# A change to a kernel

A Trainium2 kernel in Tile. Each change is traced through the code before it is run; then its result is given, and at the end why.

## The inputs

From the reference program:

~~~python
D_MODEL = 1024
BATCH = 1
SEQ = 512
DEPTH = 1
D_RNN = 1280
RNN_BLOCKS = 10
RNN_BW = D_RNN // RNN_BLOCKS
CONV_W = 4
LRU_C = 8.0
N_HEADS = 8
HEAD_DIM = 128
D_ATT = N_HEADS * HEAD_DIM
KV_RANK = 256
IDX_HEADS = 8
IDX_DIM = 64
TOPK_MAX = 256
Q_BLOCK = 128
IDX_SCALE = IDX_DIM ** -0.5 * IDX_HEADS ** -0.5
ATT_SCALE = HEAD_DIM ** -0.5
N_GROUPS = 4
EXP_PER_GROUP = 8
N_EXPERTS = N_GROUPS * EXP_PER_GROUP
TOP_K_INNER = 2
D_EXPERT = 512
MOE_BLOCK = 128
N_BRANCH = 2
EPS = 1e-6
SPLITS = (D_RNN, D_RNN, D_ATT, KV_RANK, IDX_HEADS * IDX_DIM, IDX_DIM, IDX_HEADS, N_BRANCH * D_MODEL)
D_IN = sum(SPLITS)
DEPTH_2 = 2
GRID_W = 64
NA_HEADS = 8
NA_HEAD_DIM = 64
NA_WIDTH = NA_HEADS * NA_HEAD_DIM
NA_WIN_ROWS = 8
NA_WIN_COLS = 16
NA_COL_BLOCK = NA_WIN_COLS
NA_KEY_COL_BLOCK = 2 * NA_WIN_COLS
DIFF_HEADS = 4
DIFF_HEAD_DIM = 64
DIFF_QK_WIDTH = DIFF_HEADS * 2 * DIFF_HEAD_DIM
DIFF_V_WIDTH = DIFF_HEADS * 2 * DIFF_HEAD_DIM
MLA_HEADS = 8
MLA_NOPE_DIM = 64
MLA_V_DIM = 64
def setup_inputs(seed=0):
    out = dict(first_inputs(seed))
    for name, value in second_inputs(seed + 1).items():
        if name != "x":
            out[name + "_2"] = value
    return out
def setup_inputs(seed=0):
    import zlib
    import numpy as np
    out = dict(_drawn_inputs(seed))
    spreads = {}
    factors = {'b_mod': 3.206,
     'norm1_g': 5.235,
     'conv_b': 6.79,
     'b_rg_a': 8.0,
     'b_rg_x': 8.0,
     'kv_norm_g': 8.0,
     'norm2_g': 7.306,
     'b_group': 7.373,
     'b_expert': 8.0,
     'final_g': 5.48,
     'b_gate_2': 8.0,
     'na_rpb_2': 8.0,
     'diff_lambda_2': 6.224,
     'diff_subln_g_2': 8.0,
     'mla_q_norm_g_2': 8.0,
     'mla_kv_norm_g_2': 8.0,
     'w_mla_qb_2': 5.013,
     'w_mla_kvb_2': 2.988}
    for name, (base, spread) in spreads.items():
        noise = np.random.default_rng([zlib.crc32(name.encode()), seed]).standard_normal(out[name].shape)
        drawn = base * np.exp(spread * noise) if base else spread * noise
        out[name] = __import__('jax').numpy.asarray(drawn.astype(out[name].dtype))
    for name, factor in factors.items():
        out[name] = (out[name] * factor).astype(out[name].dtype)
    return out
~~~

## The kernel

This version passes the check below. Parts that the changes do not touch are left out, as marked.

~~~python
import math
from contextlib import ExitStack
import numpy as np
import concourse.bass as bass
import concourse.tile as tile
from concourse import mybir
from concourse.bass import ds
F32 = mybir.dt.float32
F32R = mybir.dt.float32r
BF16 = mybir.dt.bfloat16
I32 = mybir.dt.int32
AF = mybir.ActivationFunctionType
OP = mybir.AluOpType
AX = mybir.AxisListType.X
PSUM = bass.MemoryType.PSUM
DRAM = bass.MemoryType.DRAM
T = 512
D = 1024
NEG = -1e30
ALPHA = 4.0 ** 0.25
D_FF = 2816
SHIFT = 20.0
# ... lines 23 to 34 left out
    for i in range(4):
        for q in range(128):
            pos[i, q] = (q % 8) * 64 + 16 * i + q // 8
    for name, rot in (("rope8", 16), ("rope16", 32)):
        half = rot // 2
        inv = np.exp(np.float32(-math.log(500000.0)) * np.arange(half, dtype=np.float32) / np.float32(half)).astype(np.float32)
        ang = (pos[:, :, None] * inv[None, None, :]).astype(np.float32)
        cs = np.stack([np.cos(ang), np.sin(ang)], 0).astype(np.float32)
        c[name] = np.ascontiguousarray(cs.transpose(2, 0, 1, 3))
    m = np.zeros((128, 4, 32), np.float32)
    for n in range(4):
        ks = min(max(16 * n - 8, 0), 32)
        for q in range(128):
            qc = 16 * n + q // 8
            ws = min(max(qc - 8, 0), 48)
            kc = ks + np.arange(32)
            m[q, n] = np.where((kc >= ws) & (kc < ws + 16), 0.0, NEG)
    c["colmask"] = m
    return c
def build(ctx, tc, I, out, dbg=None):
    nc = tc.nc
    V, S, G, PE = nc.vector, nc.scalar, nc.gpsimd, nc.tensor
    cp = ctx.enter_context(tc.tile_pool(name="cp", bufs=1))
    sb = ctx.enter_context(tc.tile_pool(name="sb", bufs=1))
    pp = ctx.enter_context(tc.tile_pool(name="pp", bufs=1, space=PSUM))
    dr = ctx.enter_context(tc.tile_pool(name="dr", bufs=1, space=DRAM))
    load = nc.sync.dma_start
    NB = dict(PG=24, PT=6, SG=5, SA=9, RAW=3, WH=3, WL=3, SM=24)
    uid = [0]
    def t_(shape, dt, tag, name):
        uid[0] += 1
        return sb.tile(shape, dt, tag=tag, bufs=NB[tag], name=f"{name}_{uid[0]}")
    def pg(name, dt=F32R, shape=(128, 2, 512)):
        return t_(list(shape), dt, "PG", name)
    def pt_(name, dt=F32R, shape=(128, 2, 512)):
        return t_(list(shape), dt, "PT", name)
    def weave(*streams):
        live = [[g, n, 0] for g, n in streams]
        while live:
            s = min(live, key=lambda e: e[2] / e[1])
            s[2] += 1
            try:
                next(s[0])
            except StopIteration:
                live.remove(s)
    def pipelined(n, score, out, steps=4):
        late = None
        for h in range(n + 1):
            for i in range(steps):
                if h < n:
                    score(h, i)
                if h:
                    products = out(h - 1, i)
                    rest = late and late()
                    late = products
# ... lines 90 to 94 left out
    def sg(name, w=512, dt=F32):
        return t_([128, w], dt, "SG", name)
    def sa(name, w=512, dt=F32):
        return t_([128, w], dt, "SA", name)
    def sm(name, w, dt=F32):
        return t_([128, w], dt, "SM", name)
    def mmp(name, tag="mm"):
        uid[0] += 1
        return pp.tile([128, 512], F32, tag=tag, bufs=dict(mm=4, tr=3, po=1)[tag], name=f"{name}_{uid[0]}")
    def trp(name):
        return mmp(name, "tr")
    def const(name, shape, dt=F32):
        return cp.tile(list(shape), dt, name=name)
    def f(ap):
        return ap.bitcast(F32)
    def split(hi, lo, src, eng=None):
        S.copy(hi, src)
        (eng or V).tensor_tensor(lo, src, f(hi), OP.subtract)
    def split_sb(hi, lo, src):
        V.tensor_copy(hi, src)
        V.tensor_tensor(lo, src, f(hi), OP.subtract)
    ident = const("ident", [128, 128])
    load(ident, I["k_ident"])
# ... lines 118 to 130 left out
    def columns(specs, tag):
        rows = t_([128, 128], F32, "SG", f"rows{tag}")
        n = 0
        for name, ap, k in specs:
            src = ap.rearrange("(k p) -> k p", p=128) if len(ap.shape) == 1 else \
                ap.rearrange("a (k p) -> (a k) p", p=128)
            nc.scalar.dma_start(rows[n:n + k, :], src)
            n += k
        ps = trp(f"rowst{tag}")
        PE.transpose(ps[:, 0:n], rows[0:n, :], ident[0:n, 0:n])
        cols = const(f"cols{tag}", [128, n])
        V.tensor_copy(cols, ps[:, 0:n])
        n = 0
        for name, ap, k in specs:
            col[name] = cols[:, n:n + k]
            n += k
    columns(R0, "0")
    def rsqrt(v, n):
        y = sm("rsy", n)
        S.activation(y, v, AF.Abs_reciprocal_sqrt)
        t = sm("rst", n)
        V.tensor_tensor(t, y, y, OP.mult)
        V.scalar_tensor_tensor(t, t, -0.5, v, OP.mult, OP.mult)
        V.scalar_tensor_tensor(t, t, 1.5, y, OP.add, OP.mult)
        return t
    def exp_small(out, x, n):
# ... lines 157 to 169 left out
        V.tensor_tensor(out, p, ki.bitcast(F32), OP.mult)
    def bn_part(src, st=None, j=0, k=1):
        if st is None:
            st = sm("bst", 6 * k)
        V.bn_stats(st[:, 6 * j:6 * j + 6], src)
        return st
    def bn_done(st):
        mv = sm("bmv", 2)
        V.bn_aggr(mv, st.rearrange("p (a b) -> p a b", b=6))
        return mv
    def bn(src, n):
        k = -(-n // 512)
        st = None
        for j in range(k):
            st = bn_part(src[:, j * 512:min(n, j * 512 + 512)], st, j, k)
        return bn_done(st)
    def rms_stat(src, n, eps):
        return rms_of(bn(src, n), eps)
    def rms_of(mv, eps):
        v = sm("msq", 1)
        V.scalar_tensor_tensor(v, mv[:, 0:1], mv[:, 0:1], mv[:, 1:2], OP.mult, OP.add)
        V.tensor_scalar(v, v, eps, None, OP.add)
        return rsqrt(v, 1)
    def ln_stat(mv, v):
        r = rsqrt(v, 1)
        nm = sm("bnm", 1)
        V.scalar_tensor_tensor(nm, mv[:, 0:1], -1.0, r, OP.mult, OP.mult)
        return r, nm
    def transposed(tiles, name, evac):
        w = tiles[0].shape[1]
        for k in range(w // 128):
            b = trp(f"{name}{k}")
            for i in range(4):
                PE.transpose(b[:, i * 128:(i + 1) * 128], tiles[i][:, k * 128:(k + 1) * 128], ident)
            evac(k, b)
    def affine_pages(tiles, gcol, bcol, name):
        pages = []
        def ev(k, b):
            s = sg("aff")
            if bcol is None:
                S.activation(s, b, AF.Copy, scale=gcol[:, k:k + 1])
            else:
                S.activation(s, b, AF.Identity, bias=bcol[:, k:k + 1], scale=gcol[:, k:k + 1])
            p = pg(name)
            split_sb(p[:, 0], p[:, 1], s)
            pages.append(p)
        transposed(tiles, name, ev)
        return pages
    def groups(kt, g):
        n = -(-kt // g)
        base, r = divmod(kt, n)
        o, k = [], 0
        for i in range(n):
            w = base + (1 if i < r else 0)
            o.append((k, w))
            k += w
        return o
    def mm3(ps, l, r, start, stop):
        mmk(ps, [(l, r)], start, stop)
    def mmk(ps, pairs, start, stop):
        for n, (l, r) in enumerate(pairs):
            PE.matmul(ps, l[0], r[1], start=start and n == 0, stop=False)
            PE.matmul(ps, l[1], r[0], start=False, stop=False)
        for n, (l, r) in enumerate(pairs):
            PE.matmul(ps, l[0], r[0], start=False, stop=stop and n == len(pairs) - 1)
    def stacked_k(src, name, view=lambda t: t):
        p = pg(name)
        for m in range(2):
            own, other = slice(64 * m, 64 * m + 64), slice(64 - 64 * m, 128 - 64 * m)
            S.copy(view(p[own, m]), src[own])
            V.tensor_tensor(view(p[other, m]), src[own], f(view(p[own, m])), OP.subtract)
        return p
    def stacked_q(src, name, lo=None):
        p = pg(name)
        lo = sa(name, 512, F32R) if lo is None else lo
        for m in range(2):
            own, other = slice(64 * m, 64 * m + 64), slice(64 - 64 * m, 128 - 64 * m)
            S.copy(p[own, m], src[own])
            V.tensor_tensor(lo[own], src[own], f(p[own, m]), OP.subtract)
            G.tensor_copy(p[other, m], f(p[own, m]))
        return p, lo
    def mm_stacked(ps, q, k, m, cols):
        own = slice(64 * m, 64 * m + 64)
        PE.matmul(ps, q[1][own, cols], k[own], start=True, stop=False)
        PE.matmul(ps, q[0][:, m, cols], k, start=False, stop=True)
    class FM:
        def __init__(self, W, xs, base, end, eng=None):
            self.eng = eng
            self.W, self.xs, self.base, self.end = W, xs, base, end
            self.kgs = groups(len(xs), 8)
            self.cur = -1
        def fetch(self, c0):
            gi = (c0 - self.base) // 256
            if gi != self.cur:
                self.cur = gi
                g0 = self.base + gi * 256
                self.g0 = g0
                gw = min(256, self.end - g0)
                self.raws = []
                for k0, g in self.kgs:
                    r = t_([128, g, gw], F32, "RAW", "raw")
                    load(r, self.W[k0 * 128:(k0 + g) * 128, g0:g0 + gw].rearrange("(k p) n -> p k n", p=128))
                    self.raws.append(r)
            return c0 - self.g0
        def early(self, cols, name="fm"):
            o = []
            for fm, c0 in cols:
                o0 = fm.fetch(c0)
                hi = t_([128, 8, 128], F32R, "WH", "wh")
                lo = t_([128, 8, 128], F32R, "WL", "wl")
                split(hi, lo, fm.raws[0][:, :, o0:o0 + 128], fm.eng)
                o.append((mmp(name), hi, lo))
            for tk in (slice(0, 256), slice(256, 512)):
                for ps, hi, lo in o:
                    mmk(ps[:, tk], [((hi[:, k], lo[:, k]), (x[:, 0, tk], x[:, 1, tk])) for k, x in enumerate(self.xs)], True, True)
            return [ps for ps, _, _ in o]
        def tile(self, c0, w=128, name="fm"):
            o = self.fetch(c0)
            ps = mmp(name)
            kt = len(self.xs)
            for (k0, g), raw in zip(self.kgs, self.raws):
                hi = t_([128, g, w], F32R, "WH", "wh")
                lo = t_([128, g, w], F32R, "WL", "wl")
                split(hi, lo, raw[:, :, o:o + w], self.eng)
                xs = self.xs[k0:k0 + g]
                mmk(ps[0:w, :], [((hi[:, k], lo[:, k]), (x[:, 0], x[:, 1])) for k, x in enumerate(xs)],
                    k0 == 0, k0 + g == kt)
            return ps
    class TM:
        def __init__(self, kt, W, c0, n, name="tm", lead=0, tail=0):
            self.kt, self.W, self.c0, self.n, self.name, self.lead, self.tail = kt, W, c0, n, name, lead, tail
            gr = 2048 // n
            raws = [(k, min(gr, kt - k)) for k in range(0, kt, gr)] if n == 512 else groups(kt, gr)
            self.pieces = [(k0, k1, g1) for k0, g in raws for k1, g1 in groups(g, 1024 // n)]
            self.size = dict(raws)
            self.raw = {}
            for p in self.pieces[:lead]:
                self.fetch(p[0])
            self.first = None
        def fetch(self, k0):
            n, g = self.n, self.size[k0]
            if k0 not in self.raw:
                self.raw[k0] = t_([128, g, n], F32, "RAW", "raw")
                load(self.raw[k0], self.W[k0 * 128:(k0 + g) * 128, self.c0:self.c0 + n].rearrange("(k p) n -> p k n", p=128))
            return self.raw[k0]
        def piece(self, p, page=None):
            k0, k1, g1 = p
            raw = self.fetch(k0)
            if page is not None:
                hi, lo = page("wh"), page("wl")
            else:
                hi = t_([128, g1, self.n], F32R, "WH", "wh")
                lo = t_([128, g1, self.n], F32R, "WL", "wl")
            split(hi, lo, raw[:, k1:k1 + g1, :])
            return k0 + k1, g1, hi, lo
        def prepare(self):
            if self.first is None:
                self.first = [self.piece(p) for p in self.pieces[:self.lead]]
            return self
        def run(self, xs, evac, nxt=None):
            n, kt = self.n, self.kt
            pss = [None] * 4
            def products(i, k, g, hi, lo):
                if pss[i] is None:
                    pss[i] = mmp(f"{self.name}{i}")
                tk = slice(i * 128, (i + 1) * 128)
                mmk(pss[i][:, 0:n], [((xs[k + m][:, 0, tk], xs[k + m][:, 1, tk]), (hi[:, m], lo[:, m])) for m in range(g)],
                    k == 0, k + g == kt)
# ... lines 338 to 357 left out
    def dense_tm_g(xs, W, c0, n, evac, name="tm", **k):
        yield from TM(len(xs), W, c0, n, name, **k).run(xs, evac)
    def lagging(gen, later, lag=1):
        for _ in gen:
            while len(later) > lag:
                later.pop(0)()
        while later:
            later.pop(0)()
    def dense_tm(*a, **k):
        for _ in dense_tm_g(*a, **k):
            pass
# ... lines 369 to 380 left out
    for i in range(4):
        sq = t_([128, 1024], F32, "WH", "sq")
        ms = sm("ms", 1)
        S.activation(sq, xt[i], AF.Square, accum_out=ms)
# ... lines 385 to 389 left out
    uT = []
    qps = [mmp("qi") for _ in range(4)]
    PLAN = [(1, 1, 1, 1), (0, 0, 0, 0), (1, 1, 0, 0), (1, 1, 1, 1)]
    def mod_weights(j):
        raws = []
        k0 = 0
        while k0 < 8:
            big = PLAN[j][k0 // 2]
            g = 4 if big else 2
            raw = t_([128, g, 2, 256], F32, "RAW" if big else "PT", "raw")
            for t in range(2):
                load(raw[:, :, t], w_mod[k0 * 128:(k0 + g) * 128, t * 1024 + j * 256:t * 1024 + (j + 1) * 256]
# ... lines 402 to 405 left out
    def index_weights(j):
        raw = pg("qiw", F32)
        load(raw, w_in[j * 256:(j + 1) * 256, 3840:4352].rearrange("(k p) n -> p k n", p=128))
        return raw
    def modulation(j, raws):
        acc = sa("macc")
        a2 = acc.rearrange("p (t n) -> p t n", t=2)
        for k in range(8):
            src = raws[k]
            if k == 0:
                V.tensor_scalar(a2, src, csil[:, 0:1], None, OP.mult)
            else:
                V.scalar_tensor_tensor(a2, src, csil[:, k:k + 1], a2, OP.mult, OP.add)
        return acc
    def modulated_input(j, acc):
        ps = trp("modc")
        for m in range(4):
            PE.matmul(ps[:, m:m + 1], acc[:, m * 128:(m + 1) * 128], ones[:, 0:1], start=True, stop=True)
        c2 = slice(2 * j, 2 * j + 2)
        V.tensor_tensor(modc[:, c2], ps[:, 0:2], col["b_mod"][:, c2], OP.add)
        c8 = slice(8 + 2 * j, 10 + 2 * j)
        V.tensor_tensor(modc[:, c8], ps[:, 2:4], col["b_mod"][:, c8], OP.add)
        V.scalar_tensor_tensor(A1[:, c2], modc[:, c8], 1.0, col["norm1_g"][:, c2], OP.add, OP.mult)
        for k in range(2 * j, 2 * j + 2):
            b = trp("ut")
            for i in range(4):
                PE.transpose(b[:, i * 128:(i + 1) * 128], xt[i][:, k * 128:(k + 1) * 128], ident)
            s = sg("us")
            S.activation(s, b, AF.Identity, bias=modc[:, k:k + 1], scale=A1[:, k:k + 1])
            p = pg("uT")
            split(p[:, 0], p[:, 1], s)
            uT.append(p)
    def index_queries(j, raw):
        hi = t_([128, 2, 512], F32R, "WH", "wh")
        lo = t_([128, 2, 512], F32R, "WL", "wl")
        split(hi, lo, raw, G)
        for m in range(4):
            cs = slice(m * 128, m * 128 + 128)
            mmk(qps[m], [((hi[:, t, cs], lo[:, t, cs]), (uT[2 * j + t][:, 0], uT[2 * j + t][:, 1])) for t in range(2)],
                j == 0, j == 3)
    wm = [mod_weights(0), mod_weights(1)]
    wq, acc = [], []
    for j in range(6):
        if j < 4:
            wq.append(index_weights(j))
            acc.append(modulation(j, wm[j]))
        if j < 2:
            wm.append(mod_weights(j + 2))
        if 0 < j < 5:
            modulated_input(j - 1, acc[j - 1])
        if j > 1:
            index_queries(j - 2, wq[j - 2])
    qiT = []
    for m in range(4):
        if m % 2 == 0:
            ql = pg("qil")
        qiT.append(stacked_q(qps[m], "qiT", ql[:, m % 2]))
    chat = []
    def ev_ckv(i, ps):
        r = rms_stat(ps, 256, 1e-6)
        c = sg("chat", 256)
        S.activation(c, ps, AF.Copy, scale=r)
        chat.append(c)
    dense_tm(uT, w_in, 3584, 256, ev_ckv, "ckv")
    cT = affine_pages(chat, col["kvg"], None, "cT")
    fm = FM(w_in, uT, 4352, 4424)
    ps = fm.tile(4352, 72)
    kif = sg("kif")
    S.copy(kif[0:64], ps[0:64])
    V.tensor_copy(kif[64:128], ps[0:64])
    wif = sg("wif")
    V.tensor_copy(wif[0:8], ps[64:72])
    kiT = stacked_k(kif, "kiT")
    ps = trp("wit")
    for i in range(4):
        PE.transpose(ps[:, i * 8:(i + 1) * 8], wif[0:8, i * 128:(i + 1) * 128], ident[0:8, 0:8])
    wi = const("wi", [128, 32])
    V.tensor_scalar(wi, ps[:, 0:32], 64.0 ** -0.5 * 8.0 ** -0.5, None, OP.mult)
    selp = [pg("selp", F32, (128, 1024)) for _ in range(2)]
    dist = selp[1][:, 512:1024]
    load(dist, I["k_dist"])
    selv = [None, selp[0][:, 0:256], selp[0][:, 256:640], selp[1][:, 0:512]]
    cmask = const("cmask", [128, 128])
    load(cmask, I["k_cmask"])
    sel = [cmask] + selv[1:]
    def index_scores():
        for i in range(1, 4):
            n = 128 * (i + 1)
            a = sel[i]
            for h in range(8):
                ps = trp("idx")
                mm_stacked(ps[:, 0:n], qiT[h // 2], kiT[:, h % 2, 0:n], h % 2, slice(i * 128, (i + 1) * 128))
                rl = sa("rel", n)
                S.activation(rl, ps[:, 0:n], AF.Relu)
                w = wi[:, i * 8 + h:i * 8 + h + 1]
# ... lines 501 to 506 left out
    def top_k(r0, r1):
        for r in range(r0, r1):
            for i in range(1, 4):
                m8 = sm("m8", 8)
                V.max(m8, sel[i])
                V.match_replace(sel[i], m8, sel[i], -3e38)
                yield
        if r1 == 16:
            for i in range(1, 4):
                V.tensor_scalar(sel[i], sel[i], -1e38, NEG, OP.is_gt, OP.mult)
# ... lines 517 to 543 left out
    gate_d = dr.tile([16, 128, 512], F32, name="gate_d")
    gT = []
    def gate(d):
        pga = fma.tile(4424 + 128 * d)
        th = sg("ga")
        S.activation(th, pga, AF.Sigmoid)
        load(gate_d[d], th)
    def rg_first(b, keep):
        wr = sg("rgw", 256).rearrange("p (t n) -> p t n", t=2)
        load(wr[:, 0], I["w_rg_a"][0, b])
        load(wr[:, 1], I["w_rg_x"][0, b])
        w2 = sa("rgh", 512, F32R).rearrange("p (s t n) -> p s t n", s=2, t=2)
        wh, wl = w2[:, 0], w2[:, 1]
        split(wh, wl, wr)
        ps = fmx.tile(128 * b)
        y = sa("xc")
        S.activation(y, ps, AF.Identity, bias=col["conv_b"][:, b:b + 1], scale=col["conv_w"][:, 30 + b:31 + b])
        for k in range(3):
# ... lines 562 to 566 left out
    def rg_gates(b, w2, xc, y, keep):
        wh, wl = w2[:, 0], w2[:, 1]
        pr = trp("rga")
        mm3(pr, (wh[:, 0], wl[:, 0]), (xc[:, 0], xc[:, 1]), True, True)
        pi = trp("rgx")
        mm3(pi, (wh[:, 1], wl[:, 1]), (xc[:, 0], xc[:, 1]), True, True)
        tx = pt_("tx", F32)
        t, gx = tx[:, 0], tx[:, 1]
        S.activation(t, pr, AF.Sigmoid, bias=col["b_rg_a"][:, b:b + 1])
        S.activation(gx, pi, AF.Sigmoid, bias=col["b_rg_x"][:, b:b + 1])
        G.tensor_tensor(gx, gx, y, OP.mult)
        keep.append((b, t, gx))
    def rg_decay(keep):
        ap = pt_("ra", F32)
        for n, (b, t, gx) in enumerate(keep):
# ... lines 582 to 586 left out
            rec = sg("rec")
            V.scalar_tensor_tensor(rec, t, 1.0, a, OP.subtract, OP.mult)
            V.scalar_tensor_tensor(rec, rec, 2.0, a, OP.add, OP.mult)
            V.tensor_scalar(a, rec, 2.0, -1.0, OP.mult, OP.add)
# ... lines 591 to 597 left out
    def rg_last(b, a, u, gx, y):
# ... lines 599 to 604 left out
        ps = fmg.tile(1280 + 128 * b)
        g2 = sg("g2")
        S.activation(g2, ps, AF.Square, scale=math.sqrt(0.044715))
# ... lines 608 to 632 left out
    def chain(*gs):
        for g in gs:
            yield from g
    weave((rg_lru(), 36), (chain(index_scores(), top_k(0, 8)), 50))
    A_d = dr.tile([8, 128, 512], F32, name="A_d")
    fmy = FM(I["w_rnn_out"][0], gT, 0, 1024)
    def branch_a():
        for d in range(8):
            th = sg("ga")
            load(th, gate_d[d])
            pya = fmy.tile(128 * d)
            V.tensor_tensor(th, th, pya, OP.mult)
            load(A_d[d], th)
            yield
    mod_d = dr.tile([4, 1024], F32, name="mod_d")
    def mod_rows(m0, m1):
        for m in range(m0, m1):
            a = pt_("macc", F32, (128, 1024))
            c0 = 2048 + m * 1024
            for k in range(8):
# ... lines 653 to 658 left out
                if k % 2:
                    yield
            for hf in range(2):
                cs = slice(hf * 512, hf * 512 + 512)
                br = sg("bmr", 512)
                load(br[0:1, :], I["b_mod"][:, c0 + hf * 512:c0 + hf * 512 + 512])
                ps = trp("mrow")
                PE.matmul(ps[0:1, :], ones[:, 0:1], a[:, cs], start=True, stop=True)
                V.tensor_tensor(br[0:1, :], br[0:1, :], ps[0:1, :], OP.add)
                if m == 2:
# ... lines 669 to 681 left out
    P_d = dr.tile([16 * 960], F32, name="P_d")
# ... lines 683 to 687 left out
    E_d = dr.tile([8, 16 * 512 + 64], F32, name="E_d")
# ... lines 689 to 694 left out
    Bd = dr.tile([16, 128, 512], F32, name="Bd")
# ... lines 696 to 700 left out
    for l in range(2):
# ... lines 702 to 709 left out
        nlam = const(f"nlam{l}", [128, 1])
        V.tensor_tensor(nlam, ls[:, 1:2], ls[:, 0:1], OP.subtract)
        V.tensor_scalar(nlam, nlam, -lam_inits[l], None, OP.add)
        nlams.append(nlam)
# ... lines 714 to 718 left out
    def queries(h):
        ps = fmq.tile(2560 + 128 * h)
        p = pg("qT")
        split(p[:, 0], p[:, 1], ps)
        qT[h] = p
    def gate_b():
        for d in range(10, 16):
            gate(d)
            yield
    att = []
    kv = {}
    def latent_kv(g):
        raw = t_([128, 2, 2, 256], F32, "RAW", "raw")
        for n, nm in enumerate(("w_uk", "w_uv")):
            load(raw[:, n], I[nm][0].rearrange("(k p) h d -> p k (h d)", p=128)[:, :, g * 256:g * 256 + 256])
        hi = t_([128, 2, 2, 256], F32R, "WH", "wh")
        lo = t_([128, 2, 2, 256], F32R, "WL", "wl")
        split(hi, lo, raw)
        kps, vps = [], []
        for hh in range(2):
            ps = mmp("ak")
            ks = slice(hh * 128, (hh + 1) * 128)
            mmk(ps, [((hi[:, 0, k, ks], lo[:, 0, k, ks]), (cT[k][:, 0], cT[k][:, 1])) for k in range(2)], True, True)
            p = pg("kP")
            split(p[:, 0], p[:, 1], ps)
            kps.append(p)
        for u in range(2):
            ps = mmp("av")
            for m in range(2):
                tk = slice((2 * u + m) * 128, (2 * u + m + 1) * 128)
                mmk(ps[:, m * 256:(m + 1) * 256], [((cT[k][:, 0, tk], cT[k][:, 1, tk]), (hi[:, 1, k], lo[:, 1, k]))
                                                   for k in range(2)], True, True)
            p = pg("vP")
            split(p[:, 0], p[:, 1], ps)
            vps += [p[:, :, 0:256], p[:, :, 256:512]]
        kv[g] = kps, vps
    Pr = {}
    def att_score(h, i):
        if h == 0 and i == 0:
            latent_kv(0)
            queries(0)
        if i == 3 and h < 7:
            queries(h + 1)
        if i == 3 and h % 2 and h < 7:
            latent_kv((h + 1) // 2)
        kP, q = kv[h // 2][0][h % 2], qT[h]
        n = 128 * (i + 1)
        ps = trp("as")
        tk = slice(i * 128, (i + 1) * 128)
        mm3(ps[:, 0:n], (q[:, 0, tk], q[:, 1, tk]), (kP[:, 0, 0:n], kP[:, 1, 0:n]), True, True)
        bm = sa("bm", n)
        V.scalar_tensor_tensor(bm, dist[:, 512 - n:512], 2.0 ** (-(h + 1.0)), sel[i], OP.mult, OP.add)
        V.scalar_tensor_tensor(bm, ps[:, 0:n], 128.0 ** -0.5, bm, OP.mult, OP.add)
        mx = sm("mx", 1)
        V.tensor_reduce(mx, bm, AX, OP.max)
        V.tensor_scalar(mx, mx, -1.0, -SHIFT, OP.mult, OP.add)
        su = sm("su", 1)
        S.activation(bm, bm, AF.Sigmoid, bias=mx, accum_out=su)
        V.reciprocal(su, su)
        V.tensor_scalar(bm, bm, su, None, OP.mult)
        Pr[h, i] = bm
    def att_out(h, j):
        n = 512 - 128 * j
        b = trp("apt")
        for i in range(j, 4):
            PE.transpose(b[:, (i - j) * 128:(i - j + 1) * 128], Pr[h, i][:, j * 128:(j + 1) * 128], ident)
        pt = pt_("pt")
        split(pt[:, 0, 0:n], pt[:, 1, 0:n], b[:, 0:n])
        return lambda: att_products(h, j, pt)
    def att_products(h, j, pt):
        if j == 0:
            Pr["po"] = mmp("ao", "po")
        po, vP = Pr["po"], kv[h // 2][1]
        n = 512 - 128 * j
        hd = slice((h % 2) * 128, (h % 2) * 128 + 128)
        mm3(po[:, j * 128:512], (vP[j][:, 0, hd], vP[j][:, 1, hd]), (pt[:, 0, 0:n], pt[:, 1, 0:n]), j == 0, j == 3)
        if j == 3:
            p = pg("att")
            split(p[:, 0], p[:, 1], po)
            att.append(p)
# ... lines 799 to 801 left out
    for d in range(8):
        ps = fmb.tile(128 * d)
# ... lines 804 to 809 left out
        p = pg("mT")
        hi, lo = (p[:, n].rearrange("p (c r) -> p r c", r=8) for n in range(2))
        split(hi, lo, v.rearrange("p (r c) -> p r c", r=8))
        mT.append(p)
    def row(name, src):
        t = pg(name, F32, (128, 1024))
        load(t, src.partition_broadcast(128))
        return t
    g1R = row("g1R", mod_d[0])
    carved = [None, 1024]
    def carve(name, shape, dt=F32):
        n = int(np.prod(shape[1:]))
        if carved[1] + n > 1024:
            carved[0], carved[1] = carve_pages.pop(0), 0
        a = carved[0][:, carved[1]:carved[1] + n]
        carved[1] += n
        if len(shape) == 3:
            a = a.rearrange("p (a b) -> p a b", b=shape[2])
        elif len(shape) == 4:
            a = a.rearrange("p (a b c) -> p a b c", b=shape[2], c=shape[3])
        return a if dt == F32 else a.bitcast(dt)
    carve_pages = [pg("carve", F32, (128, 1024))]
    for p in carve_pages:
        G.memset(p[:, 0:1], 0.0)
    h1 = []
    xv = I["x"][0].rearrange("(r c) d -> c r d", r=8)
    for i in range(4):
        x = [sa("h1") for _ in range(2)]
        for hf in range(2):
            load(x[hf], xv[16 * i:16 * i + 16, :, hf * 512:hf * 512 + 512])
        h1.append(x)
    iota = carve("iota", [128, 128])
    load(iota, I["k_iota"])
    aid = const("aid", [128, 4, 2])
    load(aid, I["k_aid"])
    trif = sg("trif", 128)
    load(trif, I["k_tri"])
    tri = const("tri", [128, 128], BF16)
    V.tensor_copy(tri, trif)
    oneb = const("oneb", [128, 128], BF16)
    V.memset(oneb, 1.0)
    sh2R = row("sh2R", mod_d[1])
    sc2R = row("sc2R", mod_d[2])
    u2_d = dr.tile([512, 1024], F32, name="u2_d")
    wge = t_([128, 8, 36], F32, "SG", "wge")
    load(wge[:, :, 0:4], I["w_group"][0].rearrange("(k p) n -> p k n", p=128))
    load(wge[:, :, 4:36], I["w_expert"][0].rearrange("(k p) n -> p k n", p=128))
    wgh = t_([128, 8, 36], F32R, "SG", "wgh")
    wgl = t_([128, 8, 36], F32R, "SG", "wgl")
    split_sb(wgh, wgl, wge)
    bge = const("bge", [36, 1])
    load(bge[0:4, :], I["b_group"].rearrange("o n -> n o"))
    load(bge[4:36, :], I["b_expert"].rearrange("o n -> n o"))
    lg = mmp("lg", "po")
    u2 = []
    sts, hss, later = {}, {}, []
    def ev_mix(hf):
        cs = slice(hf * 512, hf * 512 + 512)
        def ev(i, ps):
            t = sg("mixt")
            V.tensor_tensor(t, ps, g1R[:, cs], OP.mult)
            V.tensor_tensor(h1[i][hf], h1[i][hf], t, OP.add)
            sts[i] = bn_part(h1[i][hf], sts.get(i), hf, 2)
            if hf == 0:
                hss[i] = pt_("u2", F32, (128, 1024))
            G.tensor_tensor(hss[i][:, cs], h1[i][hf], sc2R[:, cs], OP.mult)
            if hf:
                modulated(i)
        return ev
    def modulated(i):
        r = rms_of(bn_done(sts[i]), 1e-6)
        u = hss[i]
        for hf in range(2):
            cs = slice(hf * 512, hf * 512 + 512)
            V.scalar_tensor_tensor(u[:, cs], u[:, cs], r, sh2R[:, cs], OP.mult, OP.add)
        later.append(lambda: logits(i, u))
    def logits(i, u):
# ... lines 887 to 889 left out
        for q in range(2):
            b = trp("u2t")
            for k in range(4):
                PE.transpose(b[:, k * 128:(k + 1) * 128], u[:, (4 * q + k) * 128:(4 * q + k + 1) * 128], ident)
            p = pt_("u2T")
            split(p[:, 0], p[:, 1], b)
            for k in range(4):
                cs = slice(k * 128, k * 128 + 128)
                ks.append(((wgh[:, 4 * q + k], wgl[:, 4 * q + k]), (p[:, 0, cs], p[:, 1, cs])))
        mmk(lg[0:36, i * 128:(i + 1) * 128], ks, True, True)
    for hf in range(2):
        lagging(dense_tm_g(mT, I["w_out"][0], hf * 512, 512, ev_mix(hf), "mix", tail=3 * hf), later, 2)
    rio = carve("rio", [128, 32])
    V.tensor_scalar(rio, iota[:, 0:32], -1.0, 32.0, OP.mult, OP.add)
    lgs = sg("lgs")
    S.activation(lgs[0:36, :], lg[0:36, :], AF.Identity, bias=bge)
    ps = trp("lgt")
    for i in range(4):
        PE.transpose(ps[:, i * 36:(i + 1) * 36], lgs[0:36, i * 128:(i + 1) * 128], ident[0:36, 0:36])
    lt = carve("lt", [128, 4, 36])
    V.tensor_copy(lt, ps[:, 0:144].rearrange("p (i n) -> p i n", n=36))
    def bc(ap, n):
        return ap.unsqueeze(2).to_broadcast([128, 4, n])
    def br(ap, n):
        return ap.unsqueeze(1).to_broadcast([128, 4, n])
    def first_max(vals, n, name, oh):
        mx = carve(name + "m", [128, 4])
        V.tensor_reduce(mx, vals, AX, OP.max)
        V.tensor_tensor(oh, vals, bc(mx, n), OP.is_equal)
        V.tensor_tensor(oh, oh, br(rio[:, 0:n], n), OP.mult)
        ix = carve(name + "i", [128, 4])
        V.tensor_reduce(ix, oh, AX, OP.max)
        V.tensor_tensor(oh, oh, bc(ix, n), OP.is_equal)
        return mx
# ... lines 924 to 937 left out
    ps = trp("rank")
    for i in range(4):
        for k in range(i + 1):
            PE.matmul(ps[:, i * 32:(i + 1) * 32], tri if k == i else oneb, ob[:, k], start=k == 0, stop=k == i)
    for k in range(4):
        PE.matmul(ps[:, 128:160], oneb, ob[:, k], start=k == 0, stop=k == 3)
    cnt = const("cnt", [128, 1])
    V.tensor_reduce(cnt, ps[:, 128:160], AX, OP.max)
# ... lines 946 to 957 left out
    def slots(tiles, base, n):
# ... lines 959 to 963 left out
        R = pt_("R", F32R, (128, 8, 128))
        V.tensor_tensor(R[:, :, 0:n], iota[:, 0:n].unsqueeze(1).to_broadcast([128, 8, n]),
                        rb.rearrange("p i j -> p (i j)").unsqueeze(2).to_broadcast([128, 8, n]), OP.is_equal)
        ps = trp("slots")
# ... lines 968 to 975 left out
        def gates():
            ps = trp("slotg")
            for m in range(8):
                PE.matmul(ps[0:n, 0:64], R[:, m, 0:n], payg[:, m // 2, m % 2], start=m == 0, stop=m == 7)
            a = sg("sg", 64)[0:n]
            V.tensor_copy(a, ps[0:n, 0:64])
            V.tensor_tensor(gt, a[:, 0:32], a[:, 32:64], OP.add)
        return tok, ids, gt, gates
    CAP = 64
# ... lines 985 to 1045 left out
    def with_eps(mv, eps):
        v = sm("bvr", 1)
        V.tensor_scalar(v, mv[:, 1:2], eps, None, OP.add)
        return v
    def rows_of(t):
        return lambda i: t[i * 128:(i + 1) * 128, :]
    Y_d = dr.tile([1024, 1024], F32, name="Y_d")
    NG = 2
# ... lines 1054 to 1058 left out
        G.indirect_dma_start(out=xg[0:n], out_offset=None, in_=u2_d[:, :],
                             in_offset=bass.IndirectOffsetOnAxis(ap=tokc, axis=0), bounds_check=511, oob_is_err=False)
# ... lines 1061 to 1073 left out
    def expert_in(W1, W3, n, xh, xl):
# ... lines 1075 to 1090 left out
        return hd
    def expert_out(hd, W2, idc, gtc, late=False, last=False):
        n = idc.shape[0]
        b = trp("hdt")
# ... lines 1095 to 1098 left out
        py = [mmp("e2")[0:n] for _ in range(2)]
# ... lines 1100 to 1124 left out
        G.indirect_dma_start(out=Y_d[:, :], out_offset=bass.IndirectOffsetOnAxis(ap=idc, axis=0), in_=y,
                             in_offset=None, bounds_check=1023, oob_is_err=False)
    def nav_weights(l):
        return TM(8, I["w_in_2"][l], 1024, 512, "nav", lead=3)
    g2R = row("g2R", mod_d[3])
    Yv = Y_d.rearrange("(t j) d -> t j d", j=2)
    xres = [dr.tile([512, 1024], F32, name=f"xres{n}") for n in range(4)]
# ... lines 1132 to 1155 left out
                def w(nm):
                    return I[nm][0, ds(e, 1)].rearrange("o k n -> (o k) n")
# ... lines 1158 to 1163 left out
    def softmax_row(ps, scale, dst, n=512):
        mx = sm("mx", 1)
        V.tensor_reduce(mx, ps, AX, OP.max)
        V.tensor_scalar(mx, mx, -scale, -SHIFT, OP.mult, OP.add)
        su = sm("su", 1)
        S.activation(dst, ps, AF.Sigmoid, bias=mx, scale=scale, accum_out=su)
        V.reciprocal(su, su)
        return su
    def p_transposed(Ps, j, name):
        b = trp(name)
        for i in range(4):
            PE.transpose(b[:, i * 128:(i + 1) * 128], Ps[i][:, j * 128:(j + 1) * 128], ident)
        p = pt_("pt")
        split(p[:, 0], p[:, 1], b)
        return p
# ... lines 1179 to 1191 left out
    def layer(l, xT, nav_tm, x_in, x_mid, x_out):
        w_in2 = I["w_in_2"][l]
        m_d = dr.tile([8, 128, 512], F32, name=f"m_d{l}")
        t_d = dr.tile([24, 128, 512], F32, name=f"t_d{l}")
# ... lines 1196 to 1198 left out
        def na_qk(j):
            ps = fq.tile(128 * j)
            naq.append(stacked_q(ps, "naq"))
            ps = fk.tile(512 + 128 * j)
            nak.append(stacked_k(ps.rearrange("p (c r) -> p c r", r=8), "nak", lambda t: t.rearrange("p (r c) -> p c r", c=64)))
        nav = {}
        def ev_nav(i, ps):
            p = pg("nav")
            split(p[:, 0], p[:, 1], ps)
            nav[i * 128] = p
        for _ in nav_tm.run(xT, ev_nav):
# ... lines 1210 to 1217 left out
        def na_score(u, _):
# ... lines 1219 to 1247 left out
            P = sa("naP")
# ... lines 1249 to 1252 left out
        def na_av(u, _):
            b = trp("napt")
            for c in range(4):
                PE.transpose(b[:, c * 128:(c + 1) * 128], nP[u][:, c * 128:(c + 1) * 128], ident)
            pt = pt_("napt")
            split(pt[:, 0], pt[:, 1], b)
            return lambda: na_products(u, pt)
# ... lines 1260 to 1282 left out
        def gate(b, d):
            ps = fgs[b].tile(3744 + 1024 * b + 128 * d)
            th = sg("bg")
            c = l * 24 + b * 8 + d
            S.activation(th, ps, AF.Sigmoid, bias=col["b_gate"][:, c:c + 1])
            return th
        def gates(b, dst, ds_=range(8)):
            for d in ds_:
                load(t_d[dst + d], gate(b, d))
                yield
        def branch(b, xs, src, mT=None):
            fb = FM(I["w_branch_2"][l, b], xs, 0, 1024)
            for d in range(8):
                th = sg("tl")
                load(th, t_d[src + d])
                pb = fb.tile(128 * d)
# ... lines 1299 to 1316 left out
                def ev_df(i, ps, t4=t4):
                    S.copy(t4[i], ps)
# ... lines 1319 to 1322 left out
                def ev_t(k, b, pages=pages, nm=nm):
                    pages.append(stacked_q(b, nm) if nm == "dfq" else stacked_k(b, nm))
# ... lines 1325 to 1327 left out
            def ev_dv(i, ps):
                p = pg("dfv")
                split(p[:, 0], p[:, 1], ps)
                dfv.append(p)
# ... lines 1332 to 1335 left out
        def df_score(h, i):
# ... lines 1337 to 1341 left out
            for m in range(2):
                ps = trp("dfs")
                mm_stacked(ps, q, kk[:, m], m, tk)
                e = sa("dfe") if m else dP[h, i // 2][:, i % 2]
                su = softmax_row(ps, 0.125, e)
                es.append((e, su))
# ... lines 1348 to 1351 left out
        def df_av(h, j):
            pt = p_transposed([dP[h, i // 2][:, i % 2] for i in range(4)], j, "dfpt")
            return lambda: df_products(h, j, pt)
        def df_products(h, j, pt):
            if j == 0:
                dP["po"] = mmp("dfo", "po")
            po = dP["po"]
            hc = slice(h * 128, h * 128 + 128)
            mm3(po, (dfv[j][:, 0, hc], dfv[j][:, 1, hc]), (pt[:, 0], pt[:, 1]), j == 0, j == 3)
            if j == 3:
                sq = sa("dfsq")
                S.activation(sq, po, AF.Square)
                o = sa("dfoc")
                S.copy(o, po)
                return lambda: df_norm(o, sq)
        def df_norm(o, sq):
            pm = trp("dfm")
            PE.matmul(pm, ones, sq, start=True, stop=True)
            V.tensor_scalar(sq, pm, 1.0 / 128, 1e-6, OP.mult, OP.add)
            y = sa("dfr")
            S.activation(y, sq, AF.Abs_reciprocal_sqrt)
            V.tensor_tensor(sq, sq, y, OP.mult)
# ... lines 1374 to 1380 left out
        def mla_project_q(filler):
            chat = []
            def ev_cq(i, ps):
                r = rms_stat(ps, 384, 1e-6)
                c = sg("cq", 384)
                S.activation(c, ps, AF.Copy, scale=r)
                chat.append(c)
            yield from dense_tm_g(xT, w_in2, 3072, 384, ev_cq, "mcq")
            next(filler)
            yield
            lat["cqT"] = affine_pages(chat, col["qng"][:, 3 * l:3 * l + 3], None, "cqT")
        def mla_project_kv(filler):
# ... lines 1393 to 1395 left out
            def ev_ckv(i, ps):
                r = rms_stat(ps[:, 0:256], 256, 1e-6)
                c = sg("ckv", 256)
                S.activation(c, ps[:, 0:256], AF.Copy, scale=r)
                chat2.append(c)
                S.copy(krt[:, i * 32:(i + 1) * 32], ps[:, 256:288])
# ... lines 1402 to 1407 left out
            for i in range(4):
                PE.transpose(b[0:32, i * 128:(i + 1) * 128], krt[:, i * 32:(i + 1) * 32], ident)
            krf = sg("krf")
            S.copy(krf[64:96], b[0:32])
# ... lines 1412 to 1415 left out
        def mla_kv():
# ... lines 1417 to 1419 left out
            for tt in (1, 0):
                raw = t_([128, 2, 8, 64], F32, "RAW", "raw")
                for k in range(2):
                    load(raw[:, k], wkv[:, k, tt])
                hi = t_([128, 2, 512], F32R, "WH", "wh")
                lo = t_([128, 2, 512], F32R, "WL", "wl")
                split(hi, lo, raw.rearrange("p k h d -> p k (h d)"))
                for i in range(4):
                    ps = mmp("mkv")
                    tk = slice(i * 128, (i + 1) * 128)
                    for k in range(2):
                        if tt:
# ... lines 1432 to 1443 left out
        def mla_q(hg):
            qbs = [pg("qb", F32, (128, 2, 384)) for _ in range(2)]
            qb = [qbs[i // 2][:, i % 2] for i in range(4)]
            def ev_qb(i, ps):
                S.copy(qb[i], ps)
            yield from dense_tm_g(lat["cqT"], I["w_mla_qb_2"][l], hg * 384, 384, ev_qb, "qb")
            for i in range(2):
                rope_rows(qbs[i].rearrange("p i (h d) -> p i h d", d=96), 64, 16, rope16, 4, 2 * i, 2)
            lat["qb", hg] = qb
            yield
        mla_out = []
        mP = {}
        def mla_qk(h):
            krP, kf4, qb = lat["krP"], lat["kf"], lat["qb", h // 4]
            b = trp("qbt")
            for j in range(4):
                PE.transpose(b[0:96, j * 128:(j + 1) * 128], qb[j][:, (h % 4) * 96:(h % 4 + 1) * 96], ident)
            q = pt_("mq")
            split(q[0:96, 0], q[0:96, 1], b[0:96])
            kk = pt_("mk")
            load(f(kk[0:64]), f(kf4[h // 2][64 * (h % 2):64 * (h % 2) + 64]))
            load(f(kk[64:96]), f(krP[64:96]))
            mP["qk", h] = q, kk
        def mla_score(h, i):
            if h == 0 and i == 0:
                mla_qk(0)
            if i == 1 and h < 7:
                mla_qk(h + 1)
            q, kk = mP["qk", h]
            tk = slice(i * 128, (i + 1) * 128)
            ps = mmp("ms")
            mm3(ps, (q[0:96, 0, tk], q[0:96, 1, tk]), (kk[0:96, 0], kk[0:96, 1]), True, True)
            if h % 3 == 2:
                if i == 0:
                    mP["raw"] = t_([128, 4, 512], F32, "RAW", "mraw")
                e = mP["raw"][:, i]
            else:
                e = sa("me")
            su = softmax_row(ps, 96.0 ** -0.5, e)
            if i % 2:
                S.activation(e, e, AF.Copy, scale=su)
            else:
                V.tensor_scalar(e, e, su, None, OP.mult)
            mP[h, i] = e
        def mla_av(h, j):
            pt = p_transposed([mP[h, i] for i in range(4)], j, "mpt")
            return lambda: mla_products(h, j, pt)
        def mla_products(h, j, pt):
            if j == 0:
                mP["po"] = mmp("mo", "po")
            po, mv = mP["po"], lat["mv"]
            def small():
                PE.matmul(po[0:64], mv[j][:, h, 0], pt[:, 1], start=False, stop=False)
            if j:
                small()
            PE.matmul(po, mv[j][:, h].rearrange("p s d -> p (s d)"), pt[:, 0], start=j == 0, stop=j == 3)
            if j == 0:
                small()
            if j == 3:
                if h % 2 == 0:
                    mP["of"] = sa("mof")
                of = mP["of"]
                of = of[64 * (h % 2):64 * (h % 2) + 64]
                S.copy(of, po[64:128])
                V.tensor_tensor(of, po[0:64], of, OP.add)
                of = mP["of"]
                if h % 2:
                    p = pg("mla_out")
# ... lines 1512 to 1515 left out
        for _ in df_project():
# ... lines 1517 to 1521 left out
        for _ in branch(2, mla_out, 8, mT):
            pass
        def residual(xs, W, src, name, norm, nxt=None):
            vs, sts, later = [], {}, []
            for i in range(4):
                v = pg("res", F32, (128, 1024))
                load(v, src[i * 128:(i + 1) * 128, :])
                vs.append(v)
            for hf in range(2):
                cs = slice(hf * 512, hf * 512 + 512)
                def ev(i, ps, cs=cs, hf=hf):
                    v = vs[i]
                    V.scalar_tensor_tensor(v[:, cs], v[:, cs], ALPHA, ps, OP.mult, OP.add)
                    sts[i] = bn_part(v[:, cs], sts.get(i), hf, 2)
                    if hf:
                        mv = bn_done(sts[i])
                        norm(i, v, mv, with_eps(mv, 1e-5), later)
                tm = TM(len(xs), W, hf * 512, 512, name, tail=4 * hf)
                lagging(tm.run(xs, ev, nxt if hf else None), later)
            return tm.next
        norm, xT = normalizer(col["ln1_g"][:, 8 * l:8 * l + 8], col["ln1_b"][:, 8 * l:8 * l + 8], I["ln1_g_2"][l], I["ln1_b_2"][l], rows_of(x_mid))
# ... lines 1543 to 1547 left out
        for j in range(22):
            pgt = first.pop(0) if j < 2 else fgt.tile(128 * j)
# ... lines 1550 to 1552 left out
            pup = first.pop(0) if j < 1 else fup.tile(D_FF + 128 * j)
# ... lines 1554 to 1568 left out
            fgR = row("fgR", I["final_g"])
    norm, xT = normalizer(col["ln_in_g"], col["ln_in_b"], I["ln_in_g_2"], I["ln_in_b_2"], rows_of(xres[0]))
    for i in range(4):
        y = ys[i]
        a = y[0]
        (G if i else V).tensor_tensor(a, a, y[1], OP.add)
        for hf in range(2):
            V.tensor_tensor(a[:, hf * 512:hf * 512 + 512], a[:, hf * 512:hf * 512 + 512], h1[i][hf], OP.add)
        ms = sm("ssq", 1)
        S.activation(y[1], a, AF.Square, accum_out=ms)
        V.tensor_tensor(a, a, fgR, OP.mult)
        mv = bn(a, 1024)
        v = sm("msq", 1)
        V.tensor_scalar(v, ms, 1e-5 / 1024, 1e-11, OP.mult, OP.add)
        V.tensor_tensor(v, v, mv[:, 1:2], OP.add)
        norm(i, a, mv, v)
    xT, nav_tm = layer(0, xT, nav_tm, xres[0], xres[1], rows_of(xres[2]))
    o4 = out.rearrange("o (r c) d -> c (o r) d", r=8)
    layer(1, xT, nav_tm, xres[2], xres[3], lambda i: o4[16 * i:16 * i + 16])
_NAMES = ['x', 'c', 'w_mod', 'b_mod', 'norm1_g', 'w_in', 'conv_w', 'conv_b', 'w_rg_a', 'b_rg_a', 'w_rg_x', 'b_rg_x',
          'lru_lambda', 'kv_norm_g', 'w_uk', 'w_uv', 'w_rnn_out', 'w_att_out', 'w_out', 'norm2_g', 'w_group', 'b_group',
          'w_expert', 'b_expert', 'moe_w1', 'moe_w3', 'moe_w2', 'final_g', 'ln_in_g_2', 'ln_in_b_2', 'w_in_2', 'b_gate_2',
          'na_rpb_2', 'diff_lambda_2', 'diff_subln_g_2', 'mla_q_norm_g_2', 'mla_kv_norm_g_2', 'w_mla_qb_2',
          'w_mla_kvb_2', 'w_branch_2', 'w_out_2', 'ln1_g_2', 'ln1_b_2', 'w_ffn_in_2', 'w_ffn_out_2', 'ln2_g_2', 'ln2_b_2']
def kernel(**inputs):
    import concourse.bacc as _bacc
    from concourse.bass_utils import run_bass_kernel_spmd as _run
    nc = _bacc.Bacc("TRN2", target_bir_lowering=False, num_devices=1)
    arrays, aps = {}, {}
    def add(key, a):
        a = np.ascontiguousarray(a)
        arrays[f"in_{key}_dram"] = a
        aps[key] = nc.dram_tensor(f"in_{key}_dram", a.shape, mybir.dt.from_np(a.dtype), kind="ExternalInput").ap()
    for name in _NAMES:
        add(name, inputs[name])
    for name, a in constants().items():
        add("k_" + name, a)
    out = nc.dram_tensor("out_0_dram", (1, T, D), F32, kind="ExternalOutput").ap()
    with tile.TileContext(nc) as tc, ExitStack() as ctx:
        build(ctx, tc, aps, out)
    r = _run(nc, [arrays], core_ids=[0])
    return r.results[0]["out_0_dram"]
~~~

## The check

Each version is built for the chip and then run in the instruction-level simulator with its race detector on. The run must end, and the outputs must be finite and agree with the reference within bounds. A version can fail by a data race, a semaphore race, a deadlock, NaN or inf, wrong values, a read of memory that it has not written, or a refusal by the build. The simulator fills memory that was never written with NaN and refuses most reads of bytes that still belong to an earlier tile. Tile gives a tile its slot at its first write; tiles of one tag take their slots in the order in which the code first writes them, while other ready work may be reordered; a deadlock over slots is found when the kernel is built.

## Change 1, to the kernel above

~~~diff
--- before.py
+++ after.py
@@ -59,7 +59,7 @@
     pp = ctx.enter_context(tc.tile_pool(name="pp", bufs=1, space=PSUM))
     dr = ctx.enter_context(tc.tile_pool(name="dr", bufs=1, space=DRAM))
     load = nc.sync.dma_start
-    NB = dict(PG=24, PT=6, SG=5, SA=9, RAW=3, WH=3, WL=3, SM=24)
+    NB = dict(PG=24, PT=6, SG=5, SA=6, LO=4, RAW=3, WH=3, WL=3, SM=24)
     uid = [0]
     def t_(shape, dt, tag, name):
         uid[0] += 1
@@ -239,18 +239,18 @@
             S.copy(view(p[own, m]), src[own])
             V.tensor_tensor(view(p[other, m]), src[own], f(view(p[own, m])), OP.subtract)
         return p
-    def stacked_q(src, name, lo=None):
+    def stacked_q(src, name):
         p = pg(name)
-        lo = sa(name, 512, F32R) if lo is None else lo
+        lo = t_([128, 2, 512], F32R, "LO", name)
         for m in range(2):
             own, other = slice(64 * m, 64 * m + 64), slice(64 - 64 * m, 128 - 64 * m)
             S.copy(p[own, m], src[own])
-            V.tensor_tensor(lo[own], src[own], f(p[own, m]), OP.subtract)
+            V.tensor_tensor(lo[own, m], src[own], f(p[own, m]), OP.subtract)
+            G.tensor_copy(lo[other, m], f(lo[own, m]))
             G.tensor_copy(p[other, m], f(p[own, m]))
         return p, lo
     def mm_stacked(ps, q, k, m, cols):
-        own = slice(64 * m, 64 * m + 64)
-        PE.matmul(ps, q[1][own, cols], k[own], start=True, stop=False)
+        PE.matmul(ps, q[1][:, m, cols], k, start=True, stop=False)
         PE.matmul(ps, q[0][:, m, cols], k, start=False, stop=True)
     class FM:
         def __init__(self, W, xs, base, end, eng=None):
@@ -457,9 +457,7 @@
             index_queries(j - 2, wq[j - 2])
     qiT = []
     for m in range(4):
-        if m % 2 == 0:
-            ql = pg("qil")
-        qiT.append(stacked_q(qps[m], "qiT", ql[:, m % 2]))
+        qiT.append(stacked_q(qps[m], "qiT"))
     chat = []
     def ev_ckv(i, ps):
         r = rms_stat(ps, 256, 1e-6)
@@ -1593,7 +1591,7 @@
 def kernel(**inputs):
     import concourse.bacc as _bacc
     from concourse.bass_utils import run_bass_kernel_spmd as _run
-    nc = _bacc.Bacc("TRN2", target_bir_lowering=False, num_devices=1)
+    nc = _bacc.Bacc("TRN2", target_bir_lowering=False, num_devices=1, dynamic_dma_scratch_size=4096)
     arrays, aps = {}, {}
     def add(key, a):
         a = np.ascontiguousarray(a)
~~~

### Trace

1. The diff, hunk by hunk.
 - `NB`: tag SA goes from 9 to 6 slots. A new tag LO has 4 slots. PG, PT, SG, RAW, WH, WL and SM keep their counts.
 - `stacked_q`: the `lo` parameter goes. `lo` becomes `[128, 2, 512]` F32R on LO, plane m is indexed, and a GpSimd copy fills the other half of each plane.
 - `mm_stacked`: the first matmul takes 128 rows of `q[1][:, m, cols]` against all of `k`.
 - `qiT`: the two `ql` pages on PG go, and the four residuals move to LO.
 - `kernel`: `dynamic_dma_scratch_size=4096` is passed to `Bacc`.

2. Arithmetic of `mm_stacked`. For m = 0, `stacked_k` puts the rounded k in rows 0-63 of plane 0 and the residual k in rows 64-127. `stacked_q` puts the rounded q in rows 0-63 and its copy in rows 64-127. The second matmul therefore gives q_hi·k_hi + q_hi·k_lo. The old first matmul gave q_lo·k_hi over 64 rows. The new one has q_lo in both halves, so it gives q_lo·k_hi + q_lo·k_lo. The extra term is the tiny fourth product of the exact expansion. For m = 1 the halves swap and the same holds. Values are not harmed.

3. Are all bytes of `lo` written before they are read? Plane 0 rows 0-63 come from `V.tensor_tensor(lo[own, m], ...)`, and rows 64-127 from `G.tensor_copy(lo[other, m], f(lo[own, m]))`. Plane 1 is the mirror image. After both trips all 2 × 512 columns of 128 rows are written, and Tile orders the copy after the subtract and the matmul after both. The GpSimd operands are SBUF on both sides, while `src`, which may be PSUM, is read only by ScalarE and VectorE. The Trainium skill's PSUM page bars GpSimd from PSUM, and no GpSimd operand here is PSUM. The cross-half copy has the shape of the existing `G.tensor_copy(p[other, m], f(p[own, m]))`: each operand covers 64 partitions through dim 0.

4. Flags: the first matmul has `start=True` and the second `stop=True` on the same `ps` columns. Both now use 128 rows, so the row group no longer differs between the two. Nothing here is left unaccumulated.

5. Callers of `stacked_q`. The printed ones are `stacked_q(qps[m], "qiT")`, `stacked_q(ps, "naq")` and `stacked_q(b, nm)`. None passes a third argument. `mm_stacked` is called from `index_scores` and `df_score` with the pair in q. Other callers, if any, are in left-out lines.

6. LO slots. The `qiT` loop writes four LO tiles, exactly 4 slots, live until the last index score. `na_qk` in layer 0 writes one per j, after index scoring is finished. The `dfq` tiles follow through `ev_t`, four per layer for a width of 512. Their order against the neighbourhood scores is partly left out. No printed line needs a fifth LO tile while four are held.

7. Space per partition. SA: 3 × 512 × 4 = 6144 bytes freed. LO: 4 × 2 × 512 × 4 = 16384 bytes added. Growth is 10240 bytes. If the scratch falls from the 16 KiB given by the Trainium skill's SBUF page to 4096, 12288 bytes are freed. The net is 2048 bytes less use. Whether the 4 KiB ring suffices for the indirect DMAs is not settled by any printed line. The page on hangs warns of descriptor overflow of the Pool carveout, so this stays a small open risk.

8. SA with 6 slots: which users hold many tiles at once? The modulation phase: `acc.append(modulation(j, ...))` writes one `macc` per j, and `modulated_input(j - 1, acc[j - 1])` reads it one trip later, so at most two are live. Closed.

9. Sparse attention: `Pr[h, i] = bm`, four per head. `att_out(h, j)` transposes `Pr[h, i]` only for `i in range(j, 4)`, so `Pr[h-1, 0]` is finished after j = 0. In `pipelined`, score(h, 0) comes before out(h-1, 0), giving 4 + 1 = 5 live. After out(h-1, 0) one is dropped and score(h, 1) restores 5. Six slots suffice here.

10. MLA: `mla_av(h, j)` reads all four `mP[h, i]` for each j. With h = 0 and h = 1 both on `sa("me")`, the seventh tile is `mP[1, 2]` and must wait for `out(0, 3)`, which the code writes later. Is that a cycle? `out(0, 3)` needs only `mP[0, *]`, a `tr` bank and a PT page, and other ready work may be reordered ahead of the waiting write. This is a stall that may resolve, so it is not counted as a certain fault.

11. The `h1` loop:
 `x = [sa("h1") for _ in range(2)]`
 `load(x[hf], xv[...])`
 Trip i = 0 first-writes tiles 1 and 2, trip 1 tiles 3 and 4, trip 2 tiles 5 and 6, and trip 3 tiles 7 and 8. All are kept in `h1`. Eight tiles of 128 × 512 F32 stand on SA. With 9 slots they fit with one over. With 6, the load of `h1[3][0]` needs the release of an earlier SA tile.

12. Can an earlier tile be released before `h1[3][0]` is written? Even if every older SA tile has been freed, the six slots hold `h1[0]` to `h1[2]`. The readers of `h1[0][0]` include `V.tensor_tensor(h1[i][hf], h1[i][hf], t, OP.add)`, the bn part, the `G.tensor_tensor` into `hss`, and, late, `V.tensor_tensor(a[...], a[...], h1[i][hf], OP.add)` in the loop over `ys` that feeds `norm`. A slot is released only after all accessors, so `h1[0][0]` is held until that late add. The same is true of each of the other five.

13. Does the late add depend on `h1[3]`? `ev_mix` for i = 3 reads and updates `h1[3][hf]`, fills `hss[3]`, and `modulated(3)` queues `logits(3, u)`, which writes `lg[0:36, 384:512]`. `S.activation(lgs[0:36, :], lg[0:36, :], ...)` reads all 512 columns, so the routing of every token waits for `h1[3]`. The `rank` sums run over `ob[:, k]` for all k, and `cnt`, the slots and the expert scatter into `Y_d` follow. The lines that fill `ys` are left out, but `Yv = Y_d.rearrange(...)` is the expert result, and it is what the residual `a + y[1] + h1` adds. The late add is thus behind the experts, the experts behind the router, and the router behind `h1[3]`.

14. The cycle: load of `h1[3][0]` → slot of an earlier `h1` tile → late residual add → expert outputs → router over four token tiles → `h1[3][0]`. Reordering cannot break it, since each link is a data dependence or a slot release. Spare SG or PG slots do not help, because the tag is SA.

15. Weighing. The stacked residual is numerically sound, fully written and legal, and space shrinks if the scratch is cut as asked. The scratch size is an uncertain, smaller risk. The eight long-lived `h1` tiles on a six-slot tag give a slot cycle on every schedule, and the build meets it before any simulation. The forecast is a deadlock found when the kernel is built.

Verdict before the run: it deadlocks (chance of passing: 3 in 100).

### Result

The version deadlocked.

~~~text
DeadlockException: Deadlock detected!
Tile h1_983_4998 (needed by I-5000, InstDMACopy from kernel.py::837) is waiting for a slot of tag 'SA' of pool 'sb' (bufs=6); all of that tag's slots are held by h1_977_4986, h1_978_4987, h1_979_4990, h1_980_4991, h1_981_4994, h1_982_4995.
Tile w2r_1285_6469 (needed by I-6470, InstDMACopy from kernel.py::1101) is waiting for a slot of tag 'RAW' of pool 'sb' (bufs=3); all of that tag's slots are held by w2r_1147_5920, w2r_1193_6103, w2r_1239_6286.
Tile wh_1094_5709 (needed by I-5711, InstTensorCopy from kernel.py::111) is waiting for a slot of tag 'WH' of pool 'sb' (bufs=3); all of that tag's slots are held by wh_1085_5673, wh_1088_5685, wh_1091_5697.
Tile w13_1176_6035 (needed by I-6036, InstDMACopy from kernel.py::1078) is waiting for a slot of tag 'PG' of pool 'sb' (bufs=24); all of that tag's slots are held by carve_976_4984, g2R_1079_5646, sc2R_987_5013, sh2R_986_5011, w13_1093_5707, w13_1097_5720, w13_1100_5732, w13_1106_5756, w13_1114_5791, w13_1117_5803, w13_1120_5815, w13_1123_5827, w13_1127_5840, w13_1130_5852, w13_1136_5876, w13_1160_5974, w13_1163_5986, w13_1166_5998, w13_1169_6010, w13_1173_6023, w2r_1152_5942, w2r_1155_5954, xg_1077_5642, xg_1078_5643.
If the tiles on a line above must be live at the same time, raise bufs= for their tag or give some of them another tag.
  line 1605, in kernel: with tile.TileContext(nc) as tc, ExitStack() as ctx:
~~~

## Trying a fix

Steps 11 to 14 found this fault. The SA line shows `h1_983_4998`, the seventh tile, waiting while `h1_977_4986` to `h1_982_4995` hold all six slots. The RAW, WH and PG lines show later expert work queued. A repair needs room for eight long-lived halves without added space; LO stands idle then.

~~~diff
--- before.py
+++ after.py
@@ -833,5 +833,6 @@
     xv = I["x"][0].rearrange("(r c) d -> c r d", r=8)
     for i in range(4):
-        x = [sa("h1") for _ in range(2)]
+        hx = t_([128, 2, 512], F32, "LO", "h1")
+        x = [hx[:, hf] for hf in range(2)]
         for hf in range(2):
             load(x[hf], xv[16 * i:16 * i + 16, :, hf * 512:hf * 512 + 512])
~~~

Four LO tiles of two planes hold the eight halves exactly. The `qiT` residuals end with index scoring, and `naq` starts from `xT`, behind the late adds, so LO closes no cycle. Pool space stays as in change 1. The main risk is MLA on six SA slots: `mP[1, 2]` must wait for `out(0, 3)`, which needs no later score. The smaller DMA scratch and left-out SA users were hidden by the first stop and remain open. Chance of passing: 66 in 100.

The patched version passed the check.

The pass confirms that `h1` on LO clears the slot cycle, and that six SA slots and the 4096-byte scratch suffice for this check; the patched version was not run on a chip. It cures the fault and keeps all of change 1. Two halves now share one slot, so neither is freed before the other. Raising SA to 8 or more would take more space and is untested; whether that space is there is not shown, and whether 8 are enough rests on left-out lines, which may use SA while the `h1` tiles are live.

## Why change 1 failed

The rule behind the message: a tile takes its slot at its first write and keeps it until its last accessor, so a tag needs as many slots as it has tiles that must live together. Before the change, `SA=9` protected these lines: the eight `h1` halves fitted with one slot to spare.

On a chip. The build stops while the instructions are being ordered, so no program exists and nothing reaches a chip.

The trace in hindsight. Steps 11 to 14 decided it. Step 7's count holds: the removed `ql` pages free no space, because PG stays at 24 slots. Its doubt over the 4096-byte scratch is settled for this check, since the patched version keeps that size and passes. Step 10 was right to count no certain fault: the MLA tiles stay on SA with six slots in the patched version, and it builds. Steps 5 and 6 rested partly on left-out lines, and step 13 on the unseen lines that fill `ys`.

To carry over. When a change lowers a tag's `bufs`, count the tiles of that tag, over all its users, that must be live at the same time, here eight `h1` tiles kept past the loop that makes them, and compare that count with the new number. A tile that waits for a slot whose last use can still run without that tile, and without anything that waits behind it, is a stall and no deadlock, as in step 10.
